# Layer-0 tail: order and timing of the output projection's early loads and partial sums, the gate load, and the last head's normalisation

A Trainium2 kernel in Tile, reviewed for correctness before it was run.

## The reference

~~~python
import math
import jax, jax.numpy as jnp
from jax import lax
import numpy as np
D_MODEL = 1024
BATCH = 1
SEQ = 1024
DEPTH = 2
N_MIXERS = 2
RMS_EPS = 1e-6
ROPE_THETA = 10000.0
Q_BLOCK = 128
MAX_POS_OFFSET = 4096
DA_HEADS = 8
DA_QK_DIM = 64
DA_V_DIM = 2 * DA_QK_DIM
DA_WIDTH = DA_HEADS * DA_V_DIM
MLA_HEADS = 8
MLA_Q_LORA = 384
MLA_KV_LORA = 256
MLA_NOPE = 128
MLA_ROPE = 64
MLA_V = 128
MLA_WIDTH = MLA_HEADS * MLA_V
MLA_IN = MLA_Q_LORA + MLA_KV_LORA + MLA_ROPE + MLA_WIDTH
kernel_name = "hybrid_diffattn_mla_adaln_encoder"
def _rmsnorm(x, g):
    xf = x.astype(jnp.float32)
    y = xf * lax.rsqrt(jnp.mean(xf * xf, axis=-1, keepdims=True) + RMS_EPS)
    return (y * g.astype(jnp.float32)).astype(x.dtype)
def _rope(x, positions):
    d = x.shape[-1]
    half = d // 2
    inv = ROPE_THETA ** (-jnp.arange(half, dtype=jnp.float32) / half)
    ang = positions.astype(jnp.float32)[..., None] * inv
    cos = jnp.cos(ang)[:, :, None, :]
    sin = jnp.sin(ang)[:, :, None, :]
    xf = x.astype(jnp.float32)
    x1, x2 = xf[..., :half], xf[..., half:]
    out = jnp.concatenate([x1 * cos - x2 * sin, x2 * cos + x1 * sin], axis=-1)
    return out.astype(x.dtype)
def _to_blocks(t):
    b, s = t.shape[:2]
    t = t.reshape((b, s // Q_BLOCK, Q_BLOCK) + t.shape[2:])
    return jnp.moveaxis(t, 1, 0)
def _from_blocks(t):
    t = jnp.moveaxis(t, 0, 1)
    return t.reshape((t.shape[0], t.shape[1] * t.shape[2]) + t.shape[3:])
def _lambda_init(layer_idx):
    return 0.8 - 0.6 * math.exp(-0.3 * layer_idx)
def _modulation(c, ada_w, ada_b):
    mod = jax.nn.silu(c) @ ada_w + ada_b
    shift, scale, gate = jnp.split(mod[:, None, :], 3, axis=-1)
    return shift, scale, gate
def _diff_attention(h, positions, w_in, lam_q1, lam_k1, lam_q2, lam_k2, subln_g, w_out, lambda_init):
    b, s, _ = h.shape
    proj = h @ w_in
    q, k, v, z = jnp.split(proj, [DA_WIDTH, 2 * DA_WIDTH, 3 * DA_WIDTH], axis=-1)
    q = _rope(q.reshape(b, s, 2 * DA_HEADS, DA_QK_DIM), positions)
    k = _rope(k.reshape(b, s, 2 * DA_HEADS, DA_QK_DIM), positions)
    q = q.reshape(b, s, DA_HEADS, 2, DA_QK_DIM)
    k = k.reshape(b, s, DA_HEADS, 2, DA_QK_DIM)
    v = v.reshape(b, s, DA_HEADS, DA_V_DIM)
    f32 = jnp.float32
    lam = (jnp.exp(jnp.sum(lam_q1.astype(f32) * lam_k1.astype(f32)))
           - jnp.exp(jnp.sum(lam_q2.astype(f32) * lam_k2.astype(f32))) + lambda_init)
    scale = DA_QK_DIM ** -0.5
    def block(qb):
        sc = jnp.einsum('bqhcd,bkhcd->bhcqk', qb, k, preferred_element_type=f32) * scale
        p = jax.nn.softmax(sc, axis=-1)
        p = p[:, :, 0] - lam * p[:, :, 1]
        return jnp.einsum('bhqk,bkhd->bqhd', p.astype(v.dtype), v)
    o = _from_blocks(lax.map(block, _to_blocks(q)))
    o = _rmsnorm(o, subln_g) * (1.0 - lambda_init)
    o = o.reshape(b, s, DA_WIDTH) * jax.nn.silu(z)
    return o @ w_out
def _mla(h, positions, w_in, q_a_norm_g, w_q_b, kv_a_norm_g, w_kv_b, w_out):
    b, s, _ = h.shape
    proj = h @ w_in
    q_a, c_kv, k_pe, z = jnp.split(
        proj, [MLA_Q_LORA, MLA_Q_LORA + MLA_KV_LORA, MLA_Q_LORA + MLA_KV_LORA + MLA_ROPE], axis=-1)
    q = (_rmsnorm(q_a, q_a_norm_g) @ w_q_b).reshape(b, s, MLA_HEADS, MLA_NOPE + MLA_ROPE)
    q_nope = q[..., :MLA_NOPE]
    q_pe = _rope(q[..., MLA_NOPE:], positions)
    k_pe = _rope(k_pe[:, :, None, :], positions)[:, :, 0]
    kv = (_rmsnorm(c_kv, kv_a_norm_g) @ w_kv_b).reshape(b, s, MLA_HEADS, MLA_NOPE + MLA_V)
    k_nope, v = kv[..., :MLA_NOPE], kv[..., MLA_NOPE:]
    scale = (MLA_NOPE + MLA_ROPE) ** -0.5
    f32 = jnp.float32
    def block(args):
        qn, qp = args
        sc = (jnp.einsum('bqhd,bkhd->bhqk', qn, k_nope, preferred_element_type=f32)
              + jnp.einsum('bqhr,bkr->bhqk', qp, k_pe, preferred_element_type=f32)) * scale
        p = jax.nn.softmax(sc, axis=-1)
        return jnp.einsum('bhqk,bkhd->bqhd', p.astype(v.dtype), v)
    o = _from_blocks(lax.map(block, (_to_blocks(q_nope), _to_blocks(q_pe))))
    o = o.reshape(b, s, MLA_WIDTH) * jax.nn.silu(z)
    return o @ w_out
def setup_inputs(seed: int = 0) -> dict:
    key = jax.random.key(seed)
    ks = jax.random.split(key, 24)
    f32 = jnp.float32
    nrm = lambda k, shape, fan_in: jax.random.normal(k, shape, f32) * (fan_in ** -0.5)
    gain = lambda k, n: 1.0 + 0.02 * jax.random.normal(k, (n,), f32)
    D = D_MODEL
    x = jax.random.normal(ks[0], (BATCH, SEQ, D), f32)
    c = jax.random.normal(ks[1], (BATCH, D), f32)
    offs = jax.random.randint(ks[2], (BATCH, 1), 0, MAX_POS_OFFSET, dtype=jnp.int32)
    positions = offs + jnp.arange(SEQ, dtype=jnp.int32)[None, :]
    return {
        "x": x,
        "c": c,
        "positions": positions,
        "ada_w0": nrm(ks[3], (D, 3 * D), D),
        "ada_b0": 0.02 * jax.random.normal(ks[4], (3 * D,), f32),
        "norm_g0": gain(ks[5], D),
        "w_in0": nrm(ks[6], (D, 4 * DA_WIDTH), D),
        "lam_q1": 0.1 * jax.random.normal(ks[7], (DA_QK_DIM,), f32),
        "lam_k1": 0.1 * jax.random.normal(ks[8], (DA_QK_DIM,), f32),
        "lam_q2": 0.1 * jax.random.normal(ks[9], (DA_QK_DIM,), f32),
        "lam_k2": 0.1 * jax.random.normal(ks[10], (DA_QK_DIM,), f32),
        "subln_g": gain(ks[11], DA_V_DIM),
        "w_out0": nrm(ks[12], (DA_WIDTH, D), DA_WIDTH),
        "ada_w1": nrm(ks[13], (D, 3 * D), D),
        "ada_b1": 0.02 * jax.random.normal(ks[14], (3 * D,), f32),
        "norm_g1": gain(ks[15], D),
        "w_in1": nrm(ks[16], (D, MLA_IN), D),
        "q_a_norm_g": gain(ks[17], MLA_Q_LORA),
        "w_q_b": nrm(ks[18], (MLA_Q_LORA, MLA_HEADS * (MLA_NOPE + MLA_ROPE)), MLA_Q_LORA),
        "kv_a_norm_g": gain(ks[19], MLA_KV_LORA),
        "w_kv_b": nrm(ks[20], (MLA_KV_LORA, MLA_HEADS * (MLA_NOPE + MLA_V)), MLA_KV_LORA),
        "w_out1": nrm(ks[21], (MLA_WIDTH, D), MLA_WIDTH),
        "final_norm_g": gain(ks[22], D),
    }
def reference(x, c, positions,
              ada_w0, ada_b0, norm_g0, w_in0, lam_q1, lam_k1, lam_q2, lam_k2, subln_g, w_out0,
              ada_w1, ada_b1, norm_g1, w_in1, q_a_norm_g, w_q_b, kv_a_norm_g, w_kv_b, w_out1,
              final_norm_g):
    ada_w = (ada_w0, ada_w1)
    ada_b = (ada_b0, ada_b1)
    norm_g = (norm_g0, norm_g1)
    for i in range(DEPTH):
        shift, scale, gate = _modulation(c, ada_w[i], ada_b[i])
        h = _rmsnorm(x, norm_g[i]) * (1.0 + scale) + shift
        if i % N_MIXERS == 0:
            y = _diff_attention(h, positions, w_in0, lam_q1, lam_k1, lam_q2, lam_k2,
                                subln_g, w_out0, _lambda_init(i))
        else:
            y = _mla(h, positions, w_in1, q_a_norm_g, w_q_b, kv_a_norm_g, w_kv_b, w_out1)
        x = x + gate * y
    return _rmsnorm(x, final_norm_g)
_drawn_inputs = setup_inputs
def setup_inputs(seed=0):
    import zlib
    import numpy as np
    out = dict(_drawn_inputs(seed))
    spreads = {}
    factors = {'ada_b0': 2.765,
     'norm_g0': 6.017,
     'lam_q1': 200.0,
     'lam_k1': 64.0,
     'lam_q2': 8.0,
     'lam_k2': 8.0,
     'subln_g': 6.983,
     'ada_b1': 4.924,
     'norm_g1': 8.0,
     'q_a_norm_g': 8.0,
     'kv_a_norm_g': 8.0,
     'final_norm_g': 19.962}
    for name, (base, spread) in spreads.items():
        noise = np.random.default_rng([zlib.crc32(name.encode()), seed]).standard_normal(out[name].shape)
        drawn = base * np.exp(spread * noise) if base else spread * noise
        out[name] = __import__('jax').numpy.asarray(drawn.astype(out[name].dtype))
    for name, factor in factors.items():
        out[name] = (out[name] * factor).astype(out[name].dtype)
    return out
~~~

## The kernel before

This version passed the check below.

Parts that the change does not touch are left out, as marked.

~~~python
import math
from contextlib import ExitStack, nullcontext
import numpy as np
import concourse.bass as bass
import concourse.tile as tile
from concourse import mybir
from concourse._compat import with_exitstack
from concourse.masks import make_identity
F32 = mybir.dt.float32
F32R = mybir.dt.float32r
I32 = mybir.dt.int32
BF16 = mybir.dt.bfloat16
AF = mybir.ActivationFunctionType
ALU = mybir.AluOpType
AX = mybir.AxisListType
PSUM = bass.MemoryType.PSUM
DRAM = bass.MemoryType.DRAM
P = 128
D = 1024
T = 1024
NT = T // P
KT = D // P
HF = 512
NH = 8
QL = 384
KVL = 256
EPS = 1e-6
_W = [("norm_g0", KT), ("ada_bsh0", KT), ("ada_bsc0", KT), ("norm_g1", KT), ("ada_bsh1", KT),
      ("ada_bsc1", KT), ("subln_g", 1), ("q_a_norm_g", 3), ("kv_a_norm_g", 2), ("inv", 1), ("ada_bg0", KT), ("ada_bg1", KT)]
VEC, NVEC = {}, 0
# ... lines 31 to 33 left out
DEF = 7
ROT = 3
# ... lines 36 to 41 left out
Z_PRE = 16
V_LATE = 6
MODS = (2, 2, 2, 2, 3, 2, 0, 0)
QA_V = 16
V_IN = 4
V1_AT = ((2, 4), (3, 4), (0, 6), (0, 6))
OT1_AT = 5
NORM_AT = 4
PRE0 = (0, 0, 0, 0, 0, 0, 1, 1, 1, 2, 1)
PRE1 = (0, 0, 1, 0, 0, 0, 1, 1, 1, 1, 0)
PLAN1 = (1, 0, 3, 6, 2, 5, 9, 4, 8, 7)
OW0 = (3, 4)
OP0 = (6, 4)
OW1 = (2, 4)
OP1 = (12, 4)
LAST = [(((0, 1, 2, 3), 0, HF),), (((0, 1), 0, HF), ((2,), 0, HF), ((3,), 0, 256), ((3,), 256, HF))]
Z_LAST = 4
FILL7 = ((0, 1, 1, 1, 1, 0),) * 4
G_WAIT = 3
G_LATE = 3
G1_AT = 7
VB = (2, 5)
WV1 = 6
ADA_B = 6
WARM_X = (4, 6, 6, 10)
WARM_H = 12
WARM_C = 32
X1_AT = 6
HL_V = (0, 1)
SPLIT_AT = 4
SWAP_AT = 2
PV_AT = 6
FACTOR_AT = (1, 3, 3)
Q_CHUNK = 6
HOLD = 5
SIN_AT = 1
SKEW1 = 3
X_ACT0 = (0, 2)
X_CUT = 256
FIN_LAG = 1
SKEW = 1
GUARD = 2.0 ** 40
FMAX = 3.4028e38
# ... lines 85 to 90 left out
def trunk(ctx: ExitStack, tc: tile.TileContext, A, out):
    nc = tc.nc
    SP, PE, V, S, G = nc.sync, nc.tensor, nc.vector, nc.scalar, nc.gpsimd
    def pool(stack, name, bufs=1, side="left", space=None):
        kw = dict(name=name, bufs=bufs, reuse_waits="tile")
        if space is not None:
            kw["space"] = space
            if space == DRAM:
                kw.pop("reuse_waits")
        else:
            kw["side"] = side
        return stack.enter_context(tc.tile_pool(**kw))
# ... lines 103 to 106 left out
    NB = {}
# ... lines 108 to 116 left out
    def bank(tag, name, shape=None):
        nonlocal turn
        if tag == "acc":
            turn += 1
            if (turn - 1) % (2 + NB.get("accx", 0)) < 2:
                return psa.tile([P, HF], F32, name=name, tag="acc", bufs=2)
            tag = "accx"
        return ps.tile(shape or [P, HF], F32, name=name, tag=tag, bufs=NB[tag])
    dr = pool(ctx, "dr", bufs=1, space=DRAM)
    wst = pool(ctx, "wst", side="right")
    vS = [[dr.tile([4, 2, P, 2, 4, P], F32, name=f"vS{l}_{f}") for f in range(2)] for l in range(2)]
    oS = [dr.tile([NH, 2, 2, P, HF], F32, name=f"oS{l}") for l in range(2)]
    x1S = dr.tile([NT, P, D], F32, name="x1S")
    zS = dr.tile([NH, 2, P, HF], F32, name="zS")
    gateS = [dr.tile([D], F32, name=f"gateS{l}") for l in range(2)]
    ident = const.tile([P, P], F32, name="ident")
    make_identity(nc, ident)
    ones = const.tile([P, P], F32, name="ones")
    V.memset(ones, 1.0)
    cosT = const.tile([P, T], F32, name="cosT")
    sinT = const.tile([P, T], F32, name="sinT")
    vec = const.tile([P, NVEC], F32, name="vec")
# ... lines 139 to 143 left out
    for l in range(2):
        a_ = const.tile([P, KT], F32, name=f"moda{l}")
        b_ = const.tile([P, KT], F32, name=f"modb{l}")
        mods.append((part(f"norm_g{l}"), part(f"ada_bsh{l}"), part(f"ada_bsc{l}"), a_, b_))
    g8 = const.tile([P, 1], F32, name="g8")
    V.tensor_scalar(g8, part("subln_g"), 0.5 * (1.0 - LAM0) * math.sqrt(P) / GUARD, None, op0=ALU.mult)
    qag, kvg, inv = part("q_a_norm_g"), part("kv_a_norm_g"), part("inv")
    neglam = const.tile([P, 1], F32, name="neglam")
    mhalf = const.tile([P, 4], F32, name="mhalf")
    V.memset(mhalf, -0.5)
    def rsqrt(w, n):
        y = sm.tile([P, n], F32, name="rq_y")
        G.tensor_tensor(out=y, in0=w, in1=mhalf[:, :n], op=ALU.pow)
        return y
    def rsqrt8k(w):
        y, u = sm.tile([P, 1], F32, name="rq_y"), sm.tile([P, 1], F32, name="rq_t")
# ... lines 160 to 183 left out
    def fetch_strip(srcs, nks, held=None):
        raws = []
        for src, nk in zip(srcs, nks):
            raw = wst.tile([P, HF], F32, name="wraw", tag="wraw", bufs=2)
            if held is None:
                SP.dma_start(raw[:, : nk * P], src)
            else:
# ... lines 191 to 200 left out
    def split_raw(raw, nk, wp=None, pair_of=None, lo_on=None):
# ... lines 202 to 205 left out
        else:
            h_ = (wp or wst).tile([P, HF], F32R, name="wh", tag="whl", bufs=4 if wp else 6)
            l_ = (wp or wst).tile([P, HF], F32R, name="wl", tag="whl", bufs=4 if wp else 6)
# ... lines 209 to 237 left out
    def gen_strips(items, w=None):
        w = w or split_strip(items[0][0]())
        raws = items[1][0]()
        for i, (_, rhs, consume) in enumerate(items):
            nxt = ([], [])
            at = [0, 5][: len(raws)]
            for half in range(2):
                for k, _ in enumerate(gen_half(w, rhs, half, lambda acc, half=half, consume=consume: consume(acc, half))):
                    if half == 1 and k in at:
                        for a, b in zip(nxt, split_raw(*raws.pop(0))):
                            a += b
                        if not raws and i + 2 < len(items):
# ... lines 250 to 253 left out
    class Side:
# ... lines 255 to 258 left out
        def tick(self):
            if self.q:
                t = self.q.pop(0)
                if t:
                    t()
# ... lines 264 to 267 left out
    class Stream:
# ... lines 269 to 271 left out
        def step(self, n):
            for _ in range(n):
                if next(self.gen, self) is self:
                    return
                self.count += 1
                side.tick()
    def rope(rp, acc, half, scale, eng=G):
        cs = slice(half * HF, half * HF + HF)
        raw = rp.tile([P, HF], F32, name="rp_raw", tag="rp", bufs=6)
        sw = rp.tile([P, HF], F32, name="rp_sw", tag="rp", bufs=6)
        r = rp.tile([P, HF], F32, name="rp_r", tag="rp", bufs=6)
# ... lines 283 to 288 left out
        r_ = eng.tensor_mul(r, raw, cosT[:, cs])
        if eng is G:
            in_turn(r_)
        def rot():
# ... lines 293 to 304 left out
    def stack_q(qa, qb, r, slot=None):
# ... lines 306 to 310 left out
        def swap():
            for t in (qa, qb):
                for to, at, c in ((slice(64, 128), slice(0, 64), 0), (slice(0, 64), slice(64, 128), 1)):
                    with behind("SP") if slot is not None else nullcontext():
                        SP.dma_start(f32v(t[to, c, :]), f32v(t[at, c, :]))
        if slot is None:
            swap()
        else:
            prep.setdefault(slot, []).append(swap)
    def store_v(l, sp, acc, tt, fh, tag="vst", bufs=None):
        v = sp.tile([P, 2, HF], F32R, name="v_hl", tag=tag, bufs=bufs or VB[l])
# ... lines 322 to 328 left out
    def load_v(vp, l, h, ths=range(2)):
        vt = []
        for th in ths:
            t = vp.tile([P, 2, 4, P], F32R, name="vt", tag="vt", bufs=3)
# ... lines 333 to 335 left out
    def transpose_p(p, pth, ptl, t, kh):
        tr = bank("tr", "tr", [P, 4, P])
        for j in range(4):
            kt = kh * 4 + j
            pin(PE.transpose(tr[:, j, :], p[:, kt * P : (kt + 1) * P], ident))
        dst = slice(t * P, (t + 1) * P)
        cp = S.copy(pth[kh][:, :, dst], tr)
        pin_last(cp)
        mk["S"] = cp.ins
        mk["V"] = V.tensor_sub(ptl[kh][:, :, dst], tr, f32v(pth[kh][:, :, dst])).ins
    def pv(o_, vt, pth, ptl, kh):
        for j in range(4):
            mm3(o_, vt[kh][:, 0, j, :], vt[kh][:, 1, j, :], pth[kh][:, j, :], ptl[kh][:, j, :], kh + j == 0, kh * 4 + j == NT - 1)
    def alloc_pt(ap_):
        pth = [ap_.tile([P, 4, 2 * P], F32R, name="pth", tag="pt", bufs=8 if ap_ is not a0b else 6) for _ in range(2)]
        ptl = [ap_.tile([P, 4, 2 * P], F32R, name="ptl", tag="pt", bufs=8 if ap_ is not a0b else 6) for _ in range(2)]
        return pth, ptl
    def softmax_part(ap_, s_ps, zs, bufs=3):
        nm = sm.tile([P, 1], F32, name="nm")
        mk["V"] = V.reduce_max(nm, s_ps, axis=AX.X, negate=True).ins
        e = ap_.tile([P, T], F32, name="e", tag="e", bufs=bufs) if ap_ else s_ps
        with tc.issue_after(mk.pop("H")) if "H" in mk else nullcontext():
            ex = S.activation(e, s_ps, AF.Exp, bias=nm, scale=1.0, accum_out=zs)
            pin_last(ex)
            mk["S"] = ex.ins
        return e
    def bcast_rows(sp, y, tag, bufs):
        d_ = dr.tile([HF], F32, name="bc_d", tag="bcd", bufs=4)
        SP.dma_start(d_.rearrange("(p t) -> p t", p=P), y)
        b = sp.tile([P, HF], F32, name="bc_s", tag=tag, bufs=bufs)
        SP.dma_start(b, d_[None, :].to_broadcast([P, HF]))
        return b, b.rearrange("p (q t) -> p t q", t=4)
    def t3(ap_):
        return ap_.rearrange("p (t q) -> p t q", t=4)
    def mod_load(src, mp, nb, tag="ada"):
        w = mp.tile([P, D], F32, name="ada", tag=tag, bufs=nb)
        SP.dma_start(w, src)
        return w
    def load_c(pl):
        c1 = pl.tile([P, D], F32, name="c1", tag="xt", bufs=6)
        SP.dma_start(c1[0:1, :], A["c"])
        return c1
    def spread_c(pl, c1):
        th = pl.tile([P, D], F32, name="cth", tag="xt", bufs=6)
# ... lines 380 to 394 left out
    def gen_gate(l, load, c2):
        gcol = sm.tile([P, KT], F32, name="gcol", tag="gcol", bufs=1)
# ... lines 397 to 422 left out
    def h_chunk(l, xn4, k, dst, hp, sub=G, wide=False, act=False, f32=None):
# ... lines 424 to 434 left out
        tmp = f32.rearrange("p (j q) -> p j q", j=4) if f32 is not None else hp.tile([P, n, P], F32, name="h32", tag="h32", bufs=2)
# ... lines 436 to 443 left out
    h0 = [[(Hp.tile([P, HF], F32R, name=f"h0h{k}_{f}"), Hp.tile([P, HF], F32R, name=f"h0l{k}_{f}")) for f in range(2)] for k in range(KT)]
# ... lines 445 to 450 left out
    def load_x(half):
        xs = []
        for j in range(4):
            if half == 1 and j > 1:
                xs.append([wp.tile([P, HF], F32, name="xth", tag="rp", bufs=6) for _ in range(2)])
            else:
                xs.append([p1.tile([P, D], F32, name="xt", tag="xt", bufs=6)])
# ... lines 458 to 461 left out
    def sq_x(xs, on_act=range(4), ss=None):
        if ss is None:
            ss = sm.tile([P, 4], F32, name="xss")[:, : len(xs)]
        for j, x_ in enumerate(xs):
            for i, piece in enumerate(x_):
                dst = ss[:, j : j + 1] if i == 0 else sm.tile([P, 1], F32, name="xs2")
                if j in on_act:
                    junk = p1.tile([P, D], BF16, name="junk", tag="junk", bufs=1)
                    with tc.issue_after(silu[0]):
                        S.activation(junk[:, : piece.shape[1]], piece, AF.Square, accum_out=dst)
                else:
                    junk = p1.tile([P, D], BF16, name="junk2", tag="h32", bufs=2)
                    with tc.issue_after(silu[1]):
                        V.tensor_tensor_reduce(out=junk[:, : piece.shape[1]], in0=piece, in1=piece, scale=1.0, scalar=0.0, op0=ALU.mult, op1=ALU.add, accum_out=dst)
                if i:
                    V.tensor_add(ss[:, j : j + 1], ss[:, j : j + 1], dst)
        return ss
    def fetch_wv(src):
        raw = p1b.tile([P, HF], F32, name="wvr", tag="wvr", bufs=2)
# ... lines 481 to 484 left out
    def split_wv(raw, eng=G):
        h_ = p1b.tile([P, HF], F32R, name="wvh", tag="wv", bufs=16)
        l_ = p1b.tile([P, HF], F32R, name="wvl", tag="wv", bufs=16)
# ... lines 488 to 493 left out
    nil = sm.tile([P, 1], F32, name="nil")
# ... lines 495 to 507 left out
    c2 = p1b.tile([P, D], F32, name="c2")
    y0 = [inv_rms(sq_x(xs0[:3], X_ACT0), 3)]
    ss3 = [sm.tile([P, 1], F32, name=f"xs3{i}") for i in range(2)]
    with tc.issue_after(silu[0]):
        S.activation(p1.tile([P, D], BF16, name="junk", tag="junk", bufs=1)[:, :HF], xs0[3][0][:, :HF], AF.Square, accum_out=ss3[0])
    junk3 = p1.tile([P, D], BF16, name="junk2", tag="h32", bufs=2)
# ... lines 514 to 520 left out
    tabS = [dr.tile([4, 32, 256], F32, name=f"tabS{i}") for i in range(3)]
    def angles():
        ang = p1.tile([P, 256], F32, name="ang", tag="rot", bufs=3)
        kk = p1.tile([P, 256], F32, name="kk", tag="rot", bufs=3)
        V.tensor_copy(ang, posi)
        V.tensor_scalar(ang, ang, inv[:, 0:1], None, op0=ALU.mult)
        MAGIC = float(1.5 * 2 ** 23)
# ... lines 528 to 530 left out
        PI = float(np.float32(3.1415925))
# ... lines 532 to 537 left out
    def sines(ang, kk):
        nsin = p1.tile([P, 256], F32, name="nsin", tag="h32", bufs=2)
# ... lines 540 to 556 left out
    def ada_pair():
        t = p1.tile([P, 2, HF], F32R, name="wq0", tag="ada", bufs=ADA_B)
# ... lines 559 to 569 left out
    for k in range(-1, KT + SKEW):
# ... lines 571 to 590 left out
        if k == 2:
            posi = p1.tile([P, 256], I32, name="posi", tag="rot", bufs=3)
# ... lines 593 to 625 left out
    ss1 = sm.tile([P, 4], F32, name="xss")
# ... lines 627 to 682 left out
    KS, QS, GZ = {}, {}, {}
    def k_done(h):
        def f(acc, half):
            rot, fin = rope(wp, acc, half, 1.0, G if h else V)
            def g():
                t = a0a.tile([P, 2, HF], F32R, name="ks", tag="ks", bufs=4)
# ... lines 689 to 692 left out
    def q_done(h):
        def f(acc, half):
            rot, fin = rope(wp, acc, half, SC0, G if h else V)
            def g():
                qa = a0a.tile([P, 2, HF], F32R, name="qa", tag="qs", bufs=4)
                qb = a0a.tile([P, 2, HF], F32R, name="qb", tag="qs", bufs=4)
# ... lines 699 to 702 left out
    def silu_gate(tp, acc):
        th = tp.tile([P, HF], F32, name="zth", tag="rp", bufs=6)
        gz = wst.tile([P, HF], F32, name="gz", tag="gz", bufs=3)
# ... lines 706 to 737 left out
    lam4 = p1b.tile([P, 4, 64], F32, name="lam4", tag="lam", bufs=1)
    SP.dma_start(lam4, A["lam"].to_broadcast([P, 4, 64]))
    lp = sm.tile([P, 2], F32, name="lp")
    for i in range(2):
# ... lines 742 to 752 left out
    def q_tile(h, half, ti, zz, ep, mid=lambda i: None):
        ql = slice(ti * P, (ti + 1) * P)
        zs = [zz[:, ti : ti + 1], sm.tile([P, 1], F32, name="z1")]
        es = []
        qa, qb = QS[h][half]
        for c in range(2):
# ... lines 759 to 762 left out
            with tc.issue_after(combined[-1]) if c == 0 and combined else nullcontext():
                es.append(softmax_part(None if c else ep, s_ps, zs[c], 1 if ep is a0a else 3))
            mid(c)
        e0, e1 = es
# ... lines 767 to 772 left out
    for tt in range(8):
        if tt == V_LATE:
            psum("ps2", sc=2, tr=1, pv=1)
            zz0 = sm.tile([P, 4], F32, name="zz")
# ... lines 777 to 790 left out
    st2b = ExitStack()
    a0b = pool(st2b, "a0b")
    def finish(o, y, l, h, half, dst, ap_, dgs):
        if dst is None:
            b, rb = bcast_rows(ap_, y, "osq", 2 if l else 4)
            def scale():
# ... lines 797 to 814 left out
        V.tensor_mul(o, o, rb)
        hi, lo = dst
        S.copy(hi, o)
        V.tensor_sub(lo, o, f32v(hi))
    def head_out(o_, o, sq):
        S.activation(sq, o_, AF.Square, scale=1.0 / GUARD)
        S.mul(o, o_, g8[:, 0:1])
    def subln(o, sq, zz, half, h, dst):
        if dst is None:
            in_turn(G.tensor_mul(o, o, GZ[h][half]))
        else:
            V.tensor_mul(o, o, GZ[h][half])
        def rest():
            pt = bank("acc" if dst is None else "tr", "ssq")
            for j in range(4):
                PE.matmul(pt[:, j : j + 1], sq[:, j * P : (j + 1) * P], ones[:, 0:1], start=True, stop=True)
            w = sm.tile([P, 4], F32, name="sl_w")
            fin = sm.tile([P, 4], F32, name="sl_f")
            V.tensor_mul(fin, zz, zz)
            V.scalar_tensor_tensor(out=w, in0=fin, scalar=P * EPS / GUARD ** 2, in1=pt[:, 0:4], op0=ALU.mult, op1=ALU.add)
            V.scalar_tensor_tensor(out=fin, in0=fin, scalar=FMAX / GUARD ** 2, in1=w, op0=ALU.mult, op1=ALU.is_ge)
            V.tensor_scalar(w, w, 3.0e38, None, op0=ALU.min)
            y = rsqrt(w, 4)
            in_turn(G.tensor_mul(y, y, fin))
            finish(o, y, 0, h, half, dst, a0b if dst is None else None, sq)
        if dst is None and h < NH - 1:
            hooks.append(rest)
        else:
            rest()
    class Tail:
        def __init__(self, qp, t, e, zz, c):
# ... lines 846 to 869 left out
    class Mate(Tail):
        def __init__(self, qp, c):
            self.qp, self.t, self.c, self.zz = qp, 1, c, c["zz"]
            self.store = dr.tile([2, P, D], F32, name="pS", tag="pS", bufs=3)
            self.onG = int(c["h"] == NH - 2)
        def move(self, t, e):
            eT = self.c["pool"].tile([P, D], F32, name="eT", tag="eT", bufs=self.c["nT"])
            mk["V"] = V.transpose(eT.rearrange("p (c k j) -> p c k j", c=4, j=32), e.rearrange("p (k c i) -> p c k i", c=4, i=32)).ins
            mk["SP"] = SP.dma_start(self.store[t], eT).ins
        def fetch(self):
            self.raw = self.c["pool"].tile([P, 2, 4, 256], F32, name="pr", tag="pr", bufs=1)
# ... lines 881 to 911 left out
    def begin():
        for f in prep.pop(now[0], ()):
            f()
    def settle(e, tail, mate, t, qp, ctx_, late):
        n = now[0]
        def load(th):
            ctx_.setdefault("vt", []).extend(load_v(ctx_["vp"], ctx_["l"], ctx_["h"], (th,)))
        if not t and qp == 0:
            prep.setdefault(n + 1, []).append(lambda: load(0))
            prep.setdefault(n + (2 if late else 4), []).insert(0, lambda: load(1))
        if mate:
            mate.move(t, e)
            if t:
                prep.setdefault(n + 2, []).append(mate.fetch)
                post.setdefault(n + SPLIT_AT, []).append(mate.high)
                post.setdefault(n + SPLIT_AT + 1, []).append(mate.low)
                due.setdefault(n + PV_AT + (qp == 0 and ctx_["h"] == NH - 2), []).extend([lambda: mate.pv(0), lambda: mate.pv(1)])
        elif t and not (late and qp == 3):
            due.setdefault(n + (3 if late and qp == 0 else 2), []).extend([lambda: tail.pv(0), lambda: tail.pv(1)])
    def after_scores(fill, i, between=False):
        todo_ = due.pop(now[0], [])
        new = hooks[:]
        if between and todo_:
            todo_.pop(0)()
        if tails[1]:
            tails[1].turn(0)
        fill(i)
        for j in range(max(2, len(todo_))):
            if todo_:
                todo_.pop(0)()
            if j < 2:
                fill(i + 1 + j)
# ... lines 944 to 959 left out
    def attn0(h, fills, extra=None, late=None):
        def close(half, o_, zz):
# ... lines 962 to 964 left out
            o = a0b.tile([P, HF], F32, name="o", tag="o", bufs=2)
            sq = a0b.tile([P, HF], F32, name="osq", tag="osq", bufs=4)
            head_out(o_, o, sq)
            subln(o, sq, zz, half, h, None)
        ctx_ = dict(pool=a0b, vp=a0b, pt=a0b, l=0, h=h, open=lambda half: None, close=close, o_={})
        for qp in range(4):
            half = qp // 2
            if qp % 2 == 0:
                zz = ctx_["zz"] = first.pop(0) if first else sm.tile([P, 4], F32, name="zz")
            for t in range(2):
# ... lines 975 to 986 left out
                if early:
                    e0 = first.pop()
                else:
                    e0 = q_tile(h, half, (qp * 2 + t) % 4, zz, a0b, mid)
                    fill(2)
                tail = Tail(qp, t, e0, zz, ctx_)
                if t and not (late and qp == 3):
                    due.setdefault(now[0] + 2, []).extend([lambda tail=tail: tail.pv(0), lambda tail=tail: tail.pv(1)])
                if not early:
                    after_scores(fill, 3)
# ... lines 997 to 1001 left out
        if late:
            run_tails(lambda i: extra(8 + i))
            while hooks:
                hooks.pop(0)()
            return ctx_["late"]
    for h in range(NH - 1):
        attn0(h, lambda i: FILL0[i])
    def load_ot(dst, src):
        for part_, src_ in zip(dst, src):
            SP.dma_start(f32v(part_), src_)
    class OutW:
        def __init__(self, l, pre, npre, nraw):
            self.l, self.pre, self.npre, self.nraw, self.late, self.nlate = l, pre, npre, nraw, None, 0
            self.gb = pre.tile([P, D], F32, name="gb", tag="gb", bufs=1)
            SP.dma_start(self.gb, gateS[l][None, :].to_broadcast([P, D]))
        def fetch(self, f, h):
            raw = self.pre.tile([P, HF], F32, name="wor", tag="wor", bufs=self.nraw)
            SP.dma_start(raw, A[f"w_out{self.l}"][f, h])
            return raw
        def load(self, f, h, spare=False):
            return self.split(self.fetch(f, h), h, spare)
        def split(self, raw, h, spare=False):
# ... lines 1024 to 1028 left out
            hi = wpool.tile([P, HF], F32R, name="woh", tag=tag, bufs=nb)
            lo = wpool.tile([P, HF], F32R, name="wol", tag=tag, bufs=nb)
# ... lines 1031 to 1038 left out
    class Pre:
        def __init__(self, OT, W0):
            self.OT, self.W0, self.accs, self.n = OT, W0, [], 0
        def step(self):
            if not self.accs:
                self.accs = [bank("acc", "oacc") for _ in range(2)]
            for i in range(2):
                mm_o(self.accs[i], self.OT, self.W0, self.n, 0, i)
            self.n += 1
    def out_proj(OT, ow, W0, pre, wpool, xpool, nlate, nx, xsrc, tile_done, group_done):
        nonlocal turn
        ow.late, ow.nlate = wpool, nlate
        for gi in range(2):
            fulls = []
            for i in range(4):
                full = xpool.tile([P, D], F32, name="xfull", tag="xfull", bufs=nx)
                SP.dma_start(full, xsrc[gi * 4 + i])
                fulls.append(full)
            for f in range(2):
# ... lines 1058 to 1063 left out
                W = []
                for h in range(NH):
                    W.append(W0[h] if first and h < len(W0) else ow.load(f, h))
                last = gi == 1 and f == 1
                def resid(i, a=0, b=HF, acc=None):
                    y = wpool.tile([P, HF], F32, name="oy", tag="oy", bufs=2)
                    cs = slice(f * HF + a, f * HF + b)
                    V.tensor_mul(y[:, a:b], (acc or accs[i])[:, a:b], ow.gb[:, cs])
                    add = V.tensor_add(fulls[i][:, cs], fulls[i][:, cs], y[:, a:b])
                    tile_done(gi * 4 + i, fulls[i], cs.start, cs.stop, add)
                if last:
                    for tiles, a, b in LAST[ow.l]:
                        part = None
                        if a:
# ... lines 1078 to 1095 left out
    def xt2k(name):
        return xp.tile([P, HF], F32R, name=name, tag="x", bufs=16)
    def pair(pl, name):
        return pl.tile([P, HF], F32R, name=name + "h"), pl.tile([P, HF], F32R, name=name + "l")
    def extra0(i):
        nonlocal xp, ow
        if i < Z_LAST:
            return
        if i == Z_LAST:
# ... lines 1105 to 1108 left out
            xp = pool(stX, "xp", side="right")
            OT.extend([(xt2k("oth0"), xt2k("otl0")), None] for _ in range(NH))
            op = pool(stO, "OT0", side="right")
            for h in EARLY:
                OT[h][1] = pair(op, f"ot{h}_")
            o7.append(op.tile([P, HF], F32, name="o7"))
            o7.append(op.tile([P, HF], F32, name="sq7"))
            pw = pool(stO, "pw0", side="right")
            ow = OutW(0, pw, *OW0)
            ot = [lambda h=h: load_ot(OT[h][0], [oS[0][h, 0, i] for i in range(2)]) for h in range(NH - 1)]
            todo.extend(pre_plan(ot, ow, OW0[0], W0))
        for _ in range(-(-len(todo) // max(1, 7 - i))):
            todo.pop(0)()
        for _ in range(PRE0[i]):
            pre0.step()
    def pre_plan(ot, ow, npre, W0):
        plan, raws = [], []
        for h in range(len(ot) + 2):
            if h < len(ot):
                plan.append(ot[h])
            if h < npre + 3:
                plan.append(lambda h=h: raws.append(ow.fetch(0, h)))
            if 2 <= h < npre + 5:
                plan.append(lambda h=h - 2: W0.append(ow.split(raws[h], h, h >= npre)))
        return plan
    EARLY = (0, 1, 2, NH - 1)
    OT, W0, o7, todo, ow = [], [], [], [], None
    pre0 = Pre(OT, W0)
    def late0(o_, zz):
        o, sq = o7
        head_out(o_, o, sq)
        return lambda: subln(o, sq, zz, 1, NH - 1, OT[NH - 1][1])
    tail0 = attn0(NH - 1, lambda i: FILL7[i] if i < Z_LAST else (0,) * 6, extra0, late0)
    assert not prep and not post and not due
    mk.clear()
# ... lines 1144 to 1147 left out
    KP = [kpp.tile([P, HF], F32R, name=f"kps{f}") for f in range(2)]
# ... lines 1149 to 1156 left out
    for h in range(3, NH - 1):
        OT[h][1] = pair(p3, f"ot{h}_")
    ss1 = [sm.tile([P, 4], F32, name="ss1") for _ in range(2)]
    def done0(tt, full, a, b, add):
# ... lines 1161 to 1163 left out
        junk = p3.tile([P, D], BF16, name="tjunk", tag="tjunk", bufs=1)
# ... lines 1165 to 1168 left out
    def group0(gi, fulls):
# ... lines 1170 to 1175 left out
            h_chunk(1, fulls, k, h1[k][gi], p3x, V, act=gi == 1, f32=h1f[k] if gi else None)
        side.add(*[None] * (G_LATE if gi else G_WAIT))
        side.add(*[lambda k=k: chunk(k) for k in ((0, 4, 1, 5, 2, 6, 3, 7) if gi else range(KT))])
        if gi == 0:
            side.add(lambda: w4.append(strip1(0)), None, lambda: w4.append(strip1(6, h1p)))
    ot = [lambda h=h: load_ot(OT[h][1], [oS[0][h, 1, i] for i in range(2)]) for h in range(NH - 1)]
    side.add(None, None, *ot[:3], tail0, *ot[3:])
    out_proj(OT, ow, W0, pre0, p3, p3x, *OP0, [A["x"][tt] for tt in range(NT)], done0, group0)
    st3.close()
    stO.close()
    stC = ExitStack()
    up = pool(stC, "u", side="right")
    def ut(name, spare=False, dt=F32R):
        return up.tile([P, HF], dt, name=name, tag="us" if spare else "u", bufs=4 if spare else 12)
    def uv(name, dt=F32R):
        return ub.tile([P, HF], dt, name=name, tag="u", bufs=8)
    TC = {}
# ... lines 1193 to 1200 left out
    def rpt(name, dt=F32):
        return wp.tile([P, HF], dt, name=name, tag="rp", bufs=6)
# ... lines 1203 to 1212 left out
    def h1q(q, half):
        return [h1[4 * q + k][half] for k in range(4)]
    def split_t(n, k, t, dst):
        TC.setdefault(n, {})[k] = dst
        S.copy(dst[0], t)
        V.tensor_sub(dst[1], t, f32v(dst[0]))
    def tmp4(name):
        return p4.tile([P, HF], F32, name=name, tag="zraw", bufs=6)
    def combos():
# ... lines 1222 to 1225 left out
        for k in range(4):
# ... lines 1227 to 1241 left out
            split_t(4, k, t4, [pl.tile([P, HF], F32R, name="t4" + x_, tag=tag, bufs=4) for x_ in "hl"])
# ... lines 1243 to 1259 left out
    def ahead(raws):
        hi, lo = [], []
        def part():
            for a, b in zip((hi, lo), split_raw(*raws.pop(0))):
                a += b
        return (hi, lo), {0: part, 5: part}
    def lora(n, dst, gvec, width, raw, part, lag):
        craw = [[None, None] for _ in range(n)]
        sums = [None, None]
        def put(i, half, acc):
# ... lines 1270 to 1272 left out
            if i == 0:
                sums[half] = pv1.tile([P, HF], F32, name="csum", tag="csum", bufs=2)
# ... lines 1275 to 1284 left out
        def norm(half):
# ... lines 1286 to 1288 left out
            wv = sm.tile([P, 4], F32, name="c_w")
            V.tensor_scalar(wv, pt[:, 0, 0:4], 1.0 / width, EPS, op0=ALU.mult, op1=ALU.add)
            y = rsqrt(wv, 4)
            rb = wp.tile([P, HF], F32, name="rb", tag="rp", bufs=6)
            def spread():
                tr = bank("tr", "rbp", [P, 4, P])
                for j in range(4):
                    PE.transpose(tr[:, j, :], y[:, j : j + 1].to_broadcast([P, P]), ident)
                S.copy(t3(rb), tr)
                scale()
# ... lines 1299 to 1308 left out
            def split(i):
                t = craw[i][half]
                dst[i][half] = hi, lo = part(), part()
                S.copy(hi, t)
                V.tensor_sub(lo, t, f32v(hi))
            norms.append(spread)
        return put
    CK, CQ = [[None, None] for _ in range(2)], [[None, None] for _ in range(3)]
    ckput = lora(2, CK, kvg, KVL, lambda: pv1.tile([P, HF], F32, name="craw", tag="wv1", bufs=4), lambda: ckp.tile([P, HF], F32R, name="ck", tag="ck", bufs=8), 1)
# ... lines 1318 to 1339 left out
    def z_fetch(p):
        for m, f in ((0, 0), (0, 1), (1, 0), (1, 1)):
            raw = p4.tile([P, HF], F32, name="zraw", tag="zraw", bufs=6)
            SP.dma_start(raw, A["w_s1"][6 + 2 * p + m, f])
            zraw.append(raw)
    def z_weights():
        for _ in range(1, NH // 2):
# ... lines 1347 to 1349 left out
            s1 = p4.tile([P, HF], F32, name="zs1", tag="zraw", bufs=6)
# ... lines 1351 to 1360 left out
    def gate_out(h, half, c_, dst):
        th = wst.tile([P, HF], F32, name="zth", tag="gz", bufs=3)
        S.activation(th, c_, AF.Tanh, scale=0.5)
        V.scalar_tensor_tensor(out=dst, in0=th, scalar=1.0, in1=c_, op0=ALU.add, op1=ALU.mult)
        SP.dma_start(zS[h, half], dst)
    qraw = []
    zw = z_weights()
# ... lines 1368 to 1375 left out
    def product(rhs):
        hi, lo = zq.pop(0)
        zq.append(next(zw, None))
        acc = bank("acc", "zacc")
# ... lines 1380 to 1409 left out
    def load_wk(fh):
        for k in range(2):
            raw = wst.tile([P, HF], F32, name="wvr", tag="wraw", bufs=2)
            SP.dma_start(raw, A["w_v1"][k, fh])
            h_, l_ = [pv1.tile([P, HF], F32R, name="wv" + x_, tag="wv1", bufs=4) if fh else ut("wv" + x_, True) for x_ in "hl"]
# ... lines 1415 to 1426 left out
    def late_q(i):
        run_norms()
        if i == 0:
            qraw.extend(fetch_strip([A["w_s1"][1, f] for f in range(2)], [4, 4]))
        if i == 2:
            load_wk(0)
# ... lines 1433 to 1441 left out
    gcol1 = sm.tile([P, KT], F32, name="gcol", tag="gcol", bufs=1)
    def gate_steps():
        cg2.extend(ut("c2h", True, F32) for _ in range(2))
        gw.extend(ut("gwh", True, F32) for _ in range(2))
        for i in range(2):
            SP.dma_start(cg2[i], A["c"][:, i * HF : i * HF + HF].to_broadcast([P, HF]))
        yield
        yield
# ... lines 1450 to 1456 left out
        for j in range(KT):
# ... lines 1458 to 1464 left out
            for i in range(2):
                yield
                with behind("V"):
                    mod_dot(gw[i], part("ada_bg1")[:, js] if i == 0 else gcol1[:, js], gcol1[:, js], cg2[i])
        SP.dma_start(gateS[1].rearrange("(p j) -> p j", p=P), gcol1)
    gate1 = gate_steps()
    st5 = ExitStack()
# ... lines 1472 to 1489 left out
    def qp_done(h):
        def f(acc, half):
            rot, fin = rope(wp, acc, half, SC1)
            def g():
                qa = ap.tile([P, 2, HF], F32R, name="qpa", tag="qps", bufs=4)
                qb = ap.tile([P, 2, HF], F32R, name="qpb", tag="qps", bufs=4)
# ... lines 1496 to 1518 left out
    def scores1(h, half, ti, zz, mid=None):
# ... lines 1520 to 1531 left out
        for i, (lhs, rhs) in enumerate(ops):
            for kc in range(2):
                pin(PE.matmul(s_ps[:, kc * HF : (kc + 1) * HF], lhs, rhs(kc), start=i == 0, stop=i == 4))
            if i == SPL1:
                if tails[0]:
                    tails[0].turn(1)
                while swing:
                    swing.pop(0)()
            if mid:
                mid(i)
        return softmax_part(ap, s_ps, zz[:, ti : ti + 1], 2)
    first1 = []
    def attn1(h, fills, extra=None, late=None):
        def open_(half):
            if late or half not in ctx_["gz"]:
                ctx_["gz"][half] = wst.tile([P, HF], F32, name="gz1", tag="gz", bufs=3)
                SP.dma_start(ctx_["gz"][half], zS[h, half])
        def factor(half, zz):
            n = now[0]
            gz = ctx_["gz"][half] = wst.tile([P, HF], F32, name="gz1", tag="gz", bufs=3)
            SP.dma_start(gz, zS[h, half])
            d_ = dr.tile([HF], F32, name="bc_d", tag="bcd", bufs=4)
            b = ap2.tile([P, HF], F32, name="bc_s", tag="osq", bufs=2)
# ... lines 1555 to 1557 left out
            def in_():
                with behind("SP"):
                    SP.dma_start(b, d_[None, :].to_broadcast([P, HF]))
            def mul():
                in_turn(G.tensor_mul(t3(gz), t3(gz), b.rearrange("p (q t) -> p t q", t=4)))
# ... lines 1563 to 1565 left out
        def close(half, o_, zz):
# ... lines 1567 to 1569 left out
            o = ap2.tile([P, HF], F32, name="o1", tag="o", bufs=2)
            V.scalar_tensor_tensor(out=o, in0=o_, scalar=0.5, in1=ctx_["gz"][half], op0=ALU.mult, op1=ALU.mult)
            if late:
                V.reciprocal(zz, zz)
                finish(o, zz, 1, h, half, None, ap2, None)
                return
            b = ctx_["b"].pop(half)
            def split():
                with behind("S"):
# ... lines 1579 to 1587 left out
        for qp in range(4):
            half = qp // 2
            if qp % 2 == 0:
                zz = ctx_["zz"] = first1.pop(0) if first1 else sm.tile([P, 4], F32, name="zz1")
            mate = Mate(qp, ctx_) if qp % 2 == 0 and not late else None
            for t in range(2):
# ... lines 1594 to 1599 left out
                early = bool(first1)
                e = first1.pop() if early else scores1(h, half, ti, zz)
                split_ = post.pop(now[0], [])
                while split_ and not late:
                    split_.pop(0)()
                tail = None if mate else Tail(qp, t, e, zz, ctx_)
                settle(e, tail, mate, t, qp, ctx_, late)
# ... lines 1607 to 1617 left out
        if late:
            run_tails(lambda i: extra(8 + i))
            while hooks:
                hooks.pop(0)()
            return ctx_["late"]
    stream1.step(QA_V)
# ... lines 1624 to 1646 left out
    zz0 = sm.tile([P, 4], F32, name="zz1")
    def v1_next(i):
        if i in V1_MID:
            v1_tile(v1_left[0], 1, *v1_buf[V1_BUF[v1_left.pop(0)]])
    v1_next(-2)
    v1_next(-1)
# ... lines 1653 to 1659 left out
    for h in range(NH - 1):
        attn1(h, lambda i: FILL1[i], lambda i: next(gate1, None))
        while late_qp:
            late_qp.pop(0)()
        stream1.step(sum(steps1[: h + 2]) - stream1.count)
    assert next(gate1, 0) == 0
    stw.close()
    stC.close()
    stO = ExitStack()
    op = pool(stO, "OT1", side="right")
    OT1 = [[pair(op, f"o1a{h}"), pair(op, f"o1b{h}") if h == NH - 1 else None] for h in range(NH)]
    o7 = [op.tile([P, HF], F32, name="o17"), op.tile([P, HF], F32, name="dg17")]
    pw = pool(stO, "pw1", side="right")
    ow = OutW(1, pw, *OW1)
    W0 = []
    pre1 = Pre(OT1, W0)
    ot = [lambda h=h: load_ot(OT1[h][0], [oS[1][h, 0, i] for i in range(2)]) for h in range(NH - 1)]
    todo = pre_plan(ot, ow, OW1[0], W0)
    todo = [todo[i] for i in PLAN1] + todo[len(PLAN1):]
    def extra1(i):
        for _ in range(-(-len(todo) // max(1, 7 - i))):
            todo.pop(0)()
        for _ in range(PRE1[i]):
            pre1.step()
    def late1(o_, zz, gz):
        o, dgs = o7
        V.scalar_tensor_tensor(out=o, in0=o_, scalar=0.5, in1=gz, op0=ALU.mult, op1=ALU.mult)
        def f():
            V.reciprocal(zz, zz)
            finish(o, zz, 1, NH - 1, 1, OT1[NH - 1][1], None, dgs)
        return f
    closing[0] = True
# ... lines 1692 to 1703 left out
    fg = p6.tile([P, D], F32, name="fg")
    SP.dma_start(fg, A["final_norm_g"].to_broadcast([P, D]))
    G.tensor_scalar(fg, fg, -1.0 / 8192, None, op0=ALU.mult)
    held = []
    w_ = [p6.tile([P, 1], F32, name=f"tw{tt}") for tt in range(NT)]
    def done1(tt, full, a, b, add):
        ss = sm.tile([P, 1], F32, name="tss")
        junk = p6.tile([P, HF], BF16, name="tjunk", tag="tjunk", bufs=1)
        S.activation(junk[:, : b - a], full[:, a:b], AF.Square, accum_out=ss)
        if tt == NT - 1 and b == D:
            with tc.issue_after(add.ins):
                held.pop()()
        w = w_[tt]
        if a == 0:
# ... lines 1718 to 1721 left out
        if b == D:
# ... lines 1723 to 1731 left out
            SP.dma_start(out[tt][:, :HF], full[:, :HF])
    out_proj(OT1, ow, W0, pre1, p6, p6, *OP1, [x1S[tt] for tt in range(NT)], done1, lambda gi, fulls: None)
    st6.close()
    stO.close()
    stX.close()
    pst.close()
_ROPE_INV = (10000.0 ** (-np.arange(32) / 32)).astype(np.float32)
def layout(inputs):
    I = {k: np.asarray(v) for k, v in inputs.items()}
    ca = np.ascontiguousarray
    A = {}
# ... lines 1743 to 1776 left out
    small["inv"] = ca(np.tile(_ROPE_INV, 4).reshape(P, 1))
# ... lines 1778 to 1789 left out
def kernel(**inputs):
# ... lines 1791 to 1793 left out
    A = layout(inputs)
    arrays, aps = {}, {}
    for name, a in A.items():
        arrays[f"in_{name}"] = a
        aps[name] = nc.dram_tensor(f"in_{name}", a.shape, mybir.dt.from_np(a.dtype), kind="ExternalInput").ap()
    out = nc.dram_tensor("out_y", (NT, P, D), F32, kind="ExternalOutput").ap()
# ... lines 1800 to 1804 left out
~~~

## The change

The change starts layer 0's output projection earlier, under the last attention head, so that the tensor engine has work where the z projection has run out. `PLAN0` reorders the preload so that the first weights arrive before the attention outputs, and the gate broadcast moves to the end of the list. `PRE0` takes its first steps at tiles 4, 5 and 6 instead of 6 and later. The last head's final normalisation is split in two, with its scaling step queued through `ends` a few side ticks later, so that the reciprocal root is off the critical path.

~~~diff
--- before.py
+++ after.py
@@ -46,9 +46,10 @@
 V_IN = 4
 V1_AT = ((2, 4), (3, 4), (0, 6), (0, 6))
 OT1_AT = 5
 NORM_AT = 4
-PRE0 = (0, 0, 0, 0, 0, 0, 1, 1, 1, 2, 1)
+PRE0 = (0, 0, 0, 0, 1, 1, 1, 0, 1, 1, 1)
+PLAN0 = (1, 3, 0, 5, 6, 2, 9, 8, 11, 4, 12, 7, 14, 15, 10, 17, 13, 18, 16, 19)
 PRE1 = (0, 0, 1, 0, 0, 0, 1, 1, 1, 1, 0)
 PLAN1 = (1, 0, 3, 6, 2, 5, 9, 4, 8, 7)
 OW0 = (3, 4)
 OP0 = (6, 4)
@@ -818,8 +819,9 @@
         V.tensor_sub(lo, o, f32v(hi))
     def head_out(o_, o, sq):
         S.activation(sq, o_, AF.Square, scale=1.0 / GUARD)
         S.mul(o, o_, g8[:, 0:1])
+    ends = []
     def subln(o, sq, zz, half, h, dst):
         if dst is None:
             in_turn(G.tensor_mul(o, o, GZ[h][half]))
         else:
@@ -835,9 +837,12 @@
             V.scalar_tensor_tensor(out=fin, in0=fin, scalar=FMAX / GUARD ** 2, in1=w, op0=ALU.mult, op1=ALU.is_ge)
             V.tensor_scalar(w, w, 3.0e38, None, op0=ALU.min)
             y = rsqrt(w, 4)
             in_turn(G.tensor_mul(y, y, fin))
-            finish(o, y, 0, h, half, dst, a0b if dst is None else None, sq)
+            if dst is None:
+                finish(o, y, 0, h, half, None, a0b, sq)
+            else:
+                ends.append(lambda: finish(o, y, 0, h, half, dst, None, sq))
         if dst is None and h < NH - 1:
             hooks.append(rest)
         else:
             rest()
@@ -1012,9 +1017,10 @@
     class OutW:
         def __init__(self, l, pre, npre, nraw):
             self.l, self.pre, self.npre, self.nraw, self.late, self.nlate = l, pre, npre, nraw, None, 0
             self.gb = pre.tile([P, D], F32, name="gb", tag="gb", bufs=1)
-            SP.dma_start(self.gb, gateS[l][None, :].to_broadcast([P, D]))
+        def gate(self):
+            SP.dma_start(self.gb, gateS[self.l][None, :].to_broadcast([P, D]))
         def fetch(self, f, h):
             raw = self.pre.tile([P, HF], F32, name="wor", tag="wor", bufs=self.nraw)
             SP.dma_start(raw, A[f"w_out{self.l}"][f, h])
             return raw
@@ -1115,9 +1121,10 @@
             o7.append(op.tile([P, HF], F32, name="sq7"))
             pw = pool(stO, "pw0", side="right")
             ow = OutW(0, pw, *OW0)
             ot = [lambda h=h: load_ot(OT[h][0], [oS[0][h, 0, i] for i in range(2)]) for h in range(NH - 1)]
-            todo.extend(pre_plan(ot, ow, OW0[0], W0))
+            plan = pre_plan(ot, ow, OW0[0], W0) + [ow.gate]
+            todo.extend(plan[j] for j in PLAN0)
         for _ in range(-(-len(todo) // max(1, 7 - i))):
             todo.pop(0)()
         for _ in range(PRE0[i]):
             pre0.step()
@@ -1178,9 +1185,9 @@
         side.add(*[lambda k=k: chunk(k) for k in ((0, 4, 1, 5, 2, 6, 3, 7) if gi else range(KT))])
         if gi == 0:
             side.add(lambda: w4.append(strip1(0)), None, lambda: w4.append(strip1(6, h1p)))
     ot = [lambda h=h: load_ot(OT[h][1], [oS[0][h, 1, i] for i in range(2)]) for h in range(NH - 1)]
-    side.add(None, None, *ot[:3], tail0, *ot[3:])
+    side.add(None, None, ot[0], tail0, *ot[1:3], lambda: ends.pop()(), *ot[3:])
     out_proj(OT, ow, W0, pre0, p3, p3x, *OP0, [A["x"][tt] for tt in range(NT)], done0, group0)
     st3.close()
     stO.close()
     stC = ExitStack()
@@ -1670,8 +1677,9 @@
     OT1 = [[pair(op, f"o1a{h}"), pair(op, f"o1b{h}") if h == NH - 1 else None] for h in range(NH)]
     o7 = [op.tile([P, HF], F32, name="o17"), op.tile([P, HF], F32, name="dg17")]
     pw = pool(stO, "pw1", side="right")
     ow = OutW(1, pw, *OW1)
+    ow.gate()
     W0 = []
     pre1 = Pre(OT1, W0)
     ot = [lambda h=h: load_ot(OT1[h][0], [oS[1][h, 0, i] for i in range(2)]) for h in range(NH - 1)]
     todo = pre_plan(ot, ow, OW1[0], W0)
~~~

## The check

The check is the build for the chip, then a run in the instruction-level simulator with its race detector on. The run must end, and the outputs must be finite and agree with the reference within bounds. The ways it can end:

A. it passes
B. a data race: two accesses to the same memory (SBUF, PSUM or DRAM) that nothing orders, a PSUM bank conflict among them
C. a semaphore race: a wait that different increments can meet, or an increment or clear that is not ordered with a wait and can change what the wait sees
D. deadlock or hang: instructions wait on each other for ever, whether the build finds the cycle, the simulator stops, or the run times out
E. NaN or inf turns up in an output or on the way
F. wrong values: finite, but they differ from the reference by more than the check allows
G. a read of memory that was never written or still holds another tile's data, or an access out of bounds
H. the build refuses the kernel: no space, an operand or instruction that the hardware rules do not allow, or a check of the builder such as low-precision accumulation
I. the chip stops the program with an error

## The review, before the run

**Preload list.** `pre_plan` with seven `ot` entries and `npre` = 3 gives 7 loads, 6 fetches and 6 splits. That is 19 entries, and `ow.gate` is entry 19. `PLAN0` has 20 numbers and names each of 0..19 once.

The fetches are 1, 3, 5, 8, 11, 14 and the splits 6, 9, 12, 15, 17, 18. Both stay in order, and every split follows its fetch, so `raws[h]` and `W0` keep their indices. The raw tag has 4 slots. Fetch 4 comes after split 0 and fetch 5 after split 1. Safe.

**Steps against loads.** The pops are 7 at tile 4, 7 at tile 5 and 6 at tile 6.
- Tile 4 has `ot0` and split 0 before step 0.
- Tile 5 has splits up to 3 before step 1.
- Tile 6 has everything before step 2.

`PRE0` still sums to 6, which matches the six entries of `W0`. Safe.

**Gate.** `gb` is written by `ow.gate` at tile 6 and first read in `resid`. Layer 1 calls `ow.gate()` at once. Safe.

**`ends`.** `tail0` appends one closure, and three ticks later `ends.pop()()` runs it. The names it holds are parameters or locals of that call. `o` and `sq` are the dedicated `o7` tiles. `OT[NH-1][1]` is only needed by token group 1. Safe as far as the shown lines go.

**PSUM tag `acc`.** This deserves the least trust. Attention runs under `psum("ps2", sc=2, tr=1, pv=1)`. A score tile of [P, 1024] fp32 is two banks, so `sc` takes 4, `tr` 1, `pv` 1 and `acc` 2. That is all 8 banks the Trainium skill's PSUM page gives per partition. There is no `accx` here, so `bank("acc")` always returns `psa.tile(..., tag="acc", bufs=2)`.

`Pre.step` takes both slots on its first call: `self.accs = [bank("acc", "oacc") for _ in range(2)]`. They are held until `resid` in `out_proj` has read them, after all eight heads have been accumulated.

The last head's half 0 also needs an `acc` slot. Its last query tile is qp = 1, t = 1, tile 3. The line `due.setdefault(now[0] + 2, [])` puts its `pv` calls at tile 5, where `close(0, ...)` calls `subln(..., None)`.

Because h = NH-1, `rest()` runs immediately and executes `pt = bank("acc" if dst is None else "tr", "ssq")`.

Before the change the first non-zero `PRE0` entry was tile 6. `ssq` at tile 5 was then written and released before `accs` took both slots. Now `PRE0[4]` is 1, so the order of first writes in tag `acc` is:
1. `accs[0]` at tile 4
2. `accs[1]` at tile 4
3. `ssq` at tile 5

Tiles of one tag get slots in that order, so `ssq` waits for an `oacc` tile to be released. That release needs head 7's matmul on `OT[7][0]`. `OT[7][0]` is the scaled output of head 7, half 0, whose factor `y` comes from `pt`, the `ssq` tile itself. The cycle is closed: `ssq` → slot of `accs` → `resid` → head 7 product → `OT[7][0]` → `y` → `ssq`.

Other users of the tag do not matter. Head 6's half 1 closes around tile 1 of head 7, and its hook runs soon after, before tile 4. The z fills stop at `Z_LAST` = 4. Half 1 of head 7 uses `tr`. Layer 1 can start at tile 2 because its `close` path shows no `ssq` bank.

The open points are the omitted lines that call `extra` and advance `now`. Whether `extra(4)` runs at the start or the end of tile 4, it precedes tile 5's `after_scores`. An extra bank for this phase would break the argument, but the count leaves none.

**Numerics and races.** The arithmetic is unchanged, and every touched buffer is a Tile tile with tracked dependencies.

Chances: A 13, B 2, C 1, D 77, E 1, F 2, G 2, H 2, I 0.

Forecast: D

## The result

The version deadlocked.

~~~text
DeadlockException: Deadlock detected!
Tile wraw_7836 (needed by I-7837, InstDMACopy from kernel.py::190) is waiting for a slot of tag 'wraw' (without tag= or offset=, a tile's tag is its name) of pool 'wst' (bufs=2); all of that tag's slots are held by wraw_7800, wraw_7802.
Tile ssq_6858 (needed by I-6859, InstMatmult from kernel.py::832) is waiting for a slot of tag 'acc' of pool 'psacc' (bufs=2); all of that tag's slots are held by oacc_6782, oacc_6783.
Tile wor_7152 (needed by I-7153, InstDMACopy from kernel.py::1025) is waiting for a slot of tag 'wor' (without tag= or offset=, a tile's tag is its name) of pool 'pw0' (bufs=4); all of that tag's slots are held by wor_6770, wor_6880, wor_6882, wor_6892.
If the tiles on a line above must be live at the same time, raise bufs= for their tag or give some of them another tag.
  line 1808, in kernel: with tile.TileContext(nc) as tc:
~~~

## The repair

A later version passed the same check. Against the failing version:

~~~diff
--- before.py
+++ after.py
@@ -821,19 +821,19 @@
         S.activation(sq, o_, AF.Square, scale=1.0 / GUARD)
         S.mul(o, o_, g8[:, 0:1])
     ends = []
     def subln(o, sq, zz, half, h, dst):
         if dst is None:
             in_turn(G.tensor_mul(o, o, GZ[h][half]))
         else:
             V.tensor_mul(o, o, GZ[h][half])
         def rest():
-            pt = bank("acc" if dst is None else "tr", "ssq")
+            pt = bank("acc" if h < NH - 1 else "tr", "ssq")
             for j in range(4):
                 PE.matmul(pt[:, j : j + 1], sq[:, j * P : (j + 1) * P], ones[:, 0:1], start=True, stop=True)
             w = sm.tile([P, 4], F32, name="sl_w")
             fin = sm.tile([P, 4], F32, name="sl_f")
             V.tensor_mul(fin, zz, zz)
             V.scalar_tensor_tensor(out=w, in0=fin, scalar=P * EPS / GUARD ** 2, in1=pt[:, 0:4], op0=ALU.mult, op1=ALU.add)
             V.scalar_tensor_tensor(out=fin, in0=fin, scalar=FMAX / GUARD ** 2, in1=w, op0=ALU.mult, op1=ALU.is_ge)
             V.tensor_scalar(w, w, 3.0e38, None, op0=ALU.min)
             y = rsqrt(w, 4)
~~~

## Why

**The fault.** `PRE0[4]` became 1, so `pre0.step()` first runs at tile 4 of the last attention head. Its first call executes `self.accs = [bank("acc", "oacc") for _ in range(2)]`, which takes both slots of tag `acc`. A further user of that tag comes after it and before the release: head 7, half 0, through `pt = bank("acc" if dst is None else "tr", "ssq")`. That call has `dst` None, and `h < NH - 1` is false, so `rest()` runs at once and is not queued in `hooks`.

**Code order.** The tile numbers fit the plan if tiles and instructions share one counter, as `wraw_7836` with I-7837 suggests.
- Tile 4 pops plan entries 1, 3, 0, 5, 6, 2, 9. Fetch 2 is `wor_6770` with its copy at 6771. Split 0 takes four numbers, `ot1` two and split 1 four, which ends at 6781. The next two numbers are `oacc_6782` and `oacc_6783`, so these are step 0 at tile 4.
- Tile 5 pops 8, 11, 4, 12, 7, 14, 15. The same count from `wor_6880` gives fetch 4 at 6882 and fetch 5 at 6892, as printed.
- `ssq_6858` lies between the two. Head 7's half 0 closes at tile 5, before that tile's `extra`.

The holder is therefore `accs`, first in code. The waiter is `ssq`, later in code. Tiles of one tag get slots in that order, so `ssq` cannot go first.

**The cycle.** `accs` are released only after `resid` has read them, and `out_proj` must first add the remaining heads, 7 among them. Head 7's half 0 needs `y`, and `y` comes from `pt`, the `ssq` tile. So `ssq` waits for `accs`, and `accs` wait for a value computed from `ssq`. Before the change the first step was at tile 6, after `ssq` had come and gone.

The other two lines of the message are later in code. `wor_7152` fits the seventh fetch, the first from `ow.load` in `out_proj`, waiting behind fetches 2 to 5. `wraw_7836` is a later strip fetch. Both vanish with the repair, which touches neither tag.

**The repair.** It is one line: `bank("acc" if h < NH - 1 else "tr", "ssq")`. Heads 0 to 6 still use `acc`, and head 7's half 1 already used `tr`. Only head 7's half 0 moves. Its `ssq` no longer queues behind `accs`, so the edge that closes the cycle is gone. This cures the fault. `tr` has a slot of its own, and its users printed ahead of this `ssq`, the transposes of `transpose_p`, do not wait for `resid`.

`PLAN0`, the gate moved into `gate()`, the `ends` split, the new `side.add` order and `PRE0` itself all stand in the version that passed. Of these, only `PRE0` put the first step ahead of `ssq`.

By the numbers, starting the steps at tile 5 would also have placed `accs` after `ssq`; not run.

**Not settled.** The line that fills `OT[NH-1][0]` is not printed, so that link rests on head 7's half 0 being part of the sum. Why splits 2 to 5 did not run, which leaves the four `wor` slots held, is not shown either. They come after `ssq` in code, and an engine order made by `in_turn` is possible.

## On a chip

No program exists to harm a chip, since the build stops at the slot wait. If the same bank order were enforced by hand-placed semaphores, it would hang, because that order and the data flow together close a cycle: this rests on the code, and on the Trainium skill's page on debugging hangs, which counts an unsatisfiable set of waits among the causes.

## The review in hindsight

The review named the fault and the letter. The deciding step was listing the first writes of tag `acc` in code order: `accs[0]` and `accs[1]` at tile 4, `ssq` at tile 5. It then followed the release of `accs` back to the value that `ssq` produces. It also saw that `rest()` runs at once for the last head, which places `ssq` at tile 5 rather than in a later hook. Counting the banks left no room for `accx` beside the two slots of `acc`; the message confirms the two slots with `bufs=2`.

One link was stated more firmly than the print allows: "`OT[7][0]` is the scaled output of head 7, half 0" has no quoted line that writes it. The review did not foresee the `wor` and `wraw` waits, but these are later in code and went away with the repair.

## What to carry to other kernels

When work that takes every slot of a tag is moved earlier and holds them for long, list all other users of that tag between its new place and its release. Ask of each one whether the release depends on its result. A user that picks its tag by a condition, as `ssq` did by `dst is None`, must be checked for the first and last trip separately. Giving the short-lived tile another tag removed the wait here and kept the earlier start.
